# A change to a kernel

A Trainium2 kernel in raw Bass. Each change is traced through the code before it is run; then its result is given, and at the end why.

## The inputs

From the reference program:

~~~python
D_MODEL = 1024
BATCH = 1
SEQ = 256
DEPTH = 2
NSA_HEADS = 8
NSA_KV_GROUPS = 2
NSA_HPG = NSA_HEADS // NSA_KV_GROUPS
NSA_HEAD_DIM = 64
NSA_WIDTH = NSA_HEADS * NSA_HEAD_DIM
NSA_KV_WIDTH = NSA_KV_GROUPS * NSA_HEAD_DIM
NSA_N_KV = 6
CMP_BLOCK = 32
CMP_STRIDE = 16
SEL_BLOCK = 64
SEL_TOP_N = 16
WINDOW = 512
NSA_QBLOCK = 64
POOL_WINDOWS = (2, 4, 8, 16)
POOL_GROUPS = len(POOL_WINDOWS)
POOL_WIDTH = D_MODEL - NSA_WIDTH
POOL_GROUP_DIM = POOL_WIDTH // POOL_GROUPS
A_IN = NSA_WIDTH + NSA_N_KV * NSA_KV_WIDTH + 3 * NSA_HEADS + POOL_WIDTH
GLA_HEADS = 4
GLA_KEY_WIDTH = D_MODEL // 2
GLA_VAL_WIDTH = D_MODEL
GLA_DK = GLA_KEY_WIDTH // GLA_HEADS
GLA_DV = GLA_VAL_WIDTH // GLA_HEADS
GLA_GATE_RANK = 16
GLA_TAU = 16.0
GLA_CHUNK = 64
C_IN = 2 * GLA_KEY_WIDTH + 2 * GLA_VAL_WIDTH + GLA_GATE_RANK
D_FF = 4 * D_MODEL
N_EVEN = (DEPTH + 1) // 2
N_ODD = DEPTH // 2
ALPHA = (2 * DEPTH) ** 0.25
BETA = (8 * DEPTH) ** -0.25
LN_EPS = 1e-5
MASK_VALUE = -1e30
DEPTH_2 = 1
def setup_inputs(seed=0):
    out = dict(first_inputs(seed))
    for name, value in second_inputs(seed + 1).items():
        if name != "x":
            out[name + "_2"] = value
    return out
def setup_inputs(seed=0):
    import zlib
    import numpy as np
    out = dict(_drawn_inputs(seed))
    spreads = {}
    factors = {'a_cmp_pos': 8.0,
     'a_cmp_b1': 21.903,
     'c_gate_b': 5.487,
     'dn_norm_g_2': 2.846,
     'sgu_ln_g_2': 6.026,
     'sgu_ln_b_2': 37.303,
     'spatial_b_2': 2.9,
     'router_group_b_2': 6.204,
     'router_expert_b_2': 32.968,
     'ln2_b_2': 2.858}
    for name, (base, spread) in spreads.items():
        noise = np.random.default_rng([zlib.crc32(name.encode()), seed]).standard_normal(out[name].shape)
        drawn = base * np.exp(spread * noise) if base else spread * noise
        out[name] = __import__('jax').numpy.asarray(drawn.astype(out[name].dtype))
    for name, factor in factors.items():
        out[name] = (out[name] * factor).astype(out[name].dtype)
    return out
~~~

## The kernel

This version passes the check below. Parts that the changes do not touch are left out, as marked.

~~~python
from contextlib import ExitStack
import concourse.bass as bass
from concourse import mybir
ALU = mybir.AluOpType
ACT = mybir.ActivationFunctionType
AX = mybir.AxisListType
F32 = mybir.dt.float32
BF16 = mybir.dt.bfloat16
F32R = mybir.dt.float32r
P = 128
T = 256
TT = T // P
D = 1024
KT = D // P
# ... lines 15 to 29 left out
PER_GROUP = NEXP // GROUPS
SLOT_TILES = GROUPS + 1
VECTORS = 16 * 14
SMALL = 16 * 8
FIRST_SMALL = 16 * 3
LEVELS = 7
BASE = 4
SUB = 1 << BASE
SQ = 32
REP = 4
def build(nc, A, out):
    def bc(ap, shape):
        return ap.broadcast_to(shape)
    with ExitStack() as ctx:
        def sb(name, shape, dt=F32):
            return ctx.enter_context(nc.sbuf_tensor(name, shape, dt))
        sems = {}
        def S(name):
            if name not in sems:
                sems[name] = ctx.enter_context(nc.semaphore(name))
            return sems[name]
# ... lines 51 to 56 left out
        x_hi, x_lo = x_both[:, 0], x_both[:, 1]
# ... lines 58 to 61 left out
        ident = sb("ident", [P, P])
# ... lines 63 to 68 left out
        hmask = sb("hmask", [P, 4])
        vec = sb("vec", [P, P])
# ... lines 71 to 83 stand in the diff
        shifts = sb("shifts", [P, GROUPS, GROUPS])
        start_of = sb("start_of", [P, GROUPS], BF16)
# ... lines 86 to 90 left out
        adt = sb("adt", [P, 2, 8])
        st = sb("st", [P, 96])
# ... lines 93 to 100 stand in the diff
        ring_e = sb("ring_e", [P, PIECE + 64])
        with nc.sbuf_tensor("AR", [P, 15500], F32) as AR:
            pass
        expert = sb("expert", [P, 13584], F32R)
        def carve(off, *dims, p=P):
            n = 1
            for d in dims:
                n *= d
            v = AR[0:p, off:off + n]
            if len(dims) == 1:
                return v
# ... lines 112 to 118 stand in the diff
                        ("b3", 8), ("norm_g", 2),
                        ("dn_g", 1), ("sp_b", 8), ("cmp_b1", 2), ("router_g", 8), ("router_b", 8)):
# ... lines 121 to 127 left out
        a_g = carve(2048, TT, 24)
# ... lines 129 to 138 left out
        a_S = carve(5664, 3, BANK)
# ... lines 140 to 146 stand in the diff
        poolw = carve(13344, 4, P)
# ... lines 148 to 161 left out
        c_k3, c_q3 = carve(12288, 4, P), carve(12800, 4, P)
# ... lines 163 to 170 stand in the diff
        s_WT = s_Bl
# ... lines 172 to 187 left out
        s_abT = carve(11276, T)
        xs_hi, xs_lo = (expert[:, o:o + KT * 3 * P].rearrange("p (k n) -> p k n", k=KT) for o in (0, 3072))
        e_y = [(x_hi[:].rearrange("p (t h) n -> p t h n", t=TT)[:, i].rearrange("p h n -> p (h n)"),
                x_lo[:].rearrange("p (t h) n -> p t h n", t=TT)[:, i].rearrange("p h n -> p (h n)")) for i in range(TT)]
# ... lines 192 to 198 stand in the diff
        e_lg = carve(14608, TT, 20)
# ... lines 200 to 208 left out
        def cols(pre, src, c0, n, first=0):
            for i in range(n):
                c = c0 + W * i
                chunks.append(((pre, first + i), [((0, P), src[:, c:c + W].rearrange("(k p) n -> p k n", p=P), (KT, W))]))
        def paired(pre, src, c0, n, first=0):
# ... lines 214 to 216 left out
        def rowsof(pre, src, r0, n, first=0):
# ... lines 218 to 296 left out
        before = []
# ... lines 298 to 303 left out
        for n, (name, parts) in enumerate(chunks):
# ... lines 305 to 319 left out
        def claim(pe, name, bank):
            n = used[bank]
            used[bank] += 1
            use[name] = bank, n
            if n:
                pe.wait_ge(S(f"evac{bank}"), n)
            return PS[:, bank, :]
        def close(ins, name, chunk=None):
            bank, n = use[name]
            ins.then_inc(S(f"full{bank}"), 1)
            pieces_for[name] = reached[0]
            filled_by[name] = len(filled)
            if chunk is not None:
                release[chunk] = f"full{bank}", n + 1
        def full(eng, name):
            bank, n = use[name]
            eng.wait_ge(S(f"full{bank}"), n + 1)
            return PS[:, bank, :]
        def evacuated(ins, name):
            ins.then_inc(S(f"evac{use[name][0]}"), 1)
# ... lines 340 to 348 left out
        def _(pe):
# ... lines 350 to 376 left out
            def products(out, a_hi, a_lo, b_hi, b_lo, first, last):
                mm(out, a_hi, b_hi, start=first, stop=False, skip_group_check=True)
                mm(out, a_hi, b_lo, start=False, stop=False, skip_group_check=True)
                return mm(out, a_lo, b_hi, start=False, stop=last, skip_group_check=True)
# ... lines 381 to 454 left out
            def with_norm(chunk, bank, l):
# ... lines 456 to 458 left out
                def high(m, b):
# ... lines 460 to 462 left out
                    else:
                        pe.wait_ge(S("x_hi"), l + 1)
# ... lines 465 to 486 left out
            def pair_with_norm(pre, i, l):
# ... lines 488 to 497 left out
                def rounded(t, b):
                    if (t, b) == (0, 1):
                        pe.wait_ge(S("x_hi"), l + 1)
# ... lines 501 to 627 left out
            def last_rows(chunks, k0, pre, ready, ln=None, then=None):
# ... lines 629 to 636 left out
                for half in range(2):
                    for i in range(2):
                        if (half, i) == (1, 1) and ln == 4:
                            routed_transposes(0)
                        elif (half, i) == (1, 1) and ln is not None:
# ... lines 642 to 646 left out
                if ln is not None and then is not None:
# ... lines 648 to 651 left out
            def turned(src, pre):
                ps = claim(pe, pre, nxt(4, 8))
                for m in range(2):
                    for t in range(TT):
# ... lines 656 to 672 stand in the diff
                    ps = claim(pe, (pre, j), 2 + j)
                    for k in (2 * j, 2 * j + 1):
                        for t in range(TT):
                            o = (k - 2 * j) * T + t * P
                            ins = nc.tensor.transpose(ps[:, o:o + P], src[:, t, k * P:(k + 1) * P], ident[:])
                    close(ins, (pre, j))
            def norm_transposes(l, t):
                for b in range(2):
                    pe.wait_ge(S("normed"), 2 * (TT * l + t) + b + 1)
                    for e in range(2):
                        ps = claim(pe, (f"nT{l}", t, b, e), 4 + 2 * b + e)
                        for i in range(2):
                            k = 4 * b + 2 * e + i
                            ins = nc.tensor.transpose(ps[:, i * P:(i + 1) * P], res[:, t, k * P:(k + 1) * P], ident[:])
                        close(ins, (f"nT{l}", t, b, e))
            def routed_transposes(t):
                for half in range(2):
                    read_out(pe, ("m4", t, half))
                for b in range(2):
                    ps = claim(pe, ("rT", t, b), 4 + 2 * t + b)
                    for i in range(4):
                        k = 4 * b + i
# ... lines 695 to 710 stand in the diff
                    pe.wait_ge(S("o_split"), TT + 2 + 4 + 4 + 1 + i)
# ... lines 712 to 847 left out
            pe.wait_ge(S("identity"), 1)
# ... lines 849 to 863 left out
            nc.tensor.transpose(ps[:, 0:P], rows, ident[:])
            ins = nc.tensor.transpose(ps[:, P:2 * P], rowc, ident[:])
# ... lines 866 to 876 left out
            close(ins, "ac1")
# ... lines 878 to 884 stand in the diff
            for g in range(2):
                mm(ps[g * 64:g * 64 + 64, 0:15], w2c[:, 0, :], a_g1[:, g * 15:g * 15 + 15], start=True, stop=True, skip_group_check=True)
            for g in range(2):
                ins = mm(ps[:, P + g * 64:P + g * 64 + 64], a_g1v[:, g].rearrange("p i c -> p (i c)"), w2c[:, 1, :], start=True, stop=True, skip_group_check=True)
# ... lines 889 to 897 stand in the diff
            read_out(pe, "ac2")
# ... lines 899 to 907 left out
            def scores(u):
# ... lines 909 to 912 left out
                mm(ps.rearrange("p (h k) -> p h k", h=nh)[:, :, t * P:nk], identb[:], maskb[:].unsqueeze(1).broadcast_to([P, nh, P]),
# ... lines 914 to 943 left out
            for g in range(2):
                for t in range(TT):
                    ins = nc.tensor.transpose(ps[:, (g * TT + t) * P:(g * TT + t + 1) * P], a_pc[:, t, 4 * g:4 * g + 4].rearrange("p h c -> p (h c)"), ident[:])
# ... lines 947 to 950 left out
            for t in range(TT):
                claim(pe, ("o", t), t)
                for g in range(2):
                    for i in range(4):
                        mm(PS[:, t, i * P:(i + 1) * P], a_vc2[:, i, 64 * g:64 * g + P], a_pcT[:, g, t, :],
                           start=(g + i == 0), stop=False, skip_group_check=True)
            for n, u in enumerate(units):
# ... lines 958 to 960 left out
                if n:
# ... lines 962 to 968 stand in the diff
                    ins = mm(ps[:, (g - 2 * j) * T:(g - 2 * j + 1) * T], poolw[:, g, :], a_r[:, g, :], start=True, stop=True)
# ... lines 970 to 991 left out
            advance(steps)
# ... lines 993 to 1003 stand in the diff
                close(ins, ("gz", t))
# ... lines 1005 to 1083 left out
            def head_transposes(what, hb, t, src):
                ps = claim(pe, (what, hb, t), nxt(0, 6))
                for h in range(4):
                    ins = nc.tensor.transpose(ps[:, h * P:(h + 1) * P], src[:, h, t * P:(t + 1) * P], ident[:])
                close(ins, (what, hb, t))
            def each_turned(name, src, t):
                ps = claim(pe, name, nxt(0, 6))
                for h in range(4):
                    ins = nc.tensor.transpose(ps[:, h * P:(h + 1) * P], src[:, t, h, :], ident[:])
                close(ins, name)
            for hb in range(2):
                if hb == 0:
                    turn[0] += 2
# ... lines 1097 to 1103 stand in the diff
                    advance(steps)
                    steps = pair("k", 0, (nxt(), nxt()))
# ... lines 1106 to 1268 left out
            pe.wait_ge(S("router_sums"), 1)
# ... lines 1270 to 1345 left out
        def _(ve):
            v = nc.vector
            steps = [0]
            def after(ins):
                steps[0] += 1
                ins.then_inc(S("vec_step"), 1)
                ve.wait_ge(S("vec_step"), steps[0])
# ... lines 1353 to 1368 left out
            def split_operand(src, k):
                h, lo = flat(o_hi[:, k:k + 2]), flat(o_lo[:, k:k + 2])
                after(v.tensor_copy(h, src))
                v.tensor_tensor(lo, src, h.bitcast(F32), ALU.subtract).then_inc(S("o_split"), 1)
# ... lines 1373 to 1385 left out
            def normalize(t):
                ve.wait_ge(S("deviation"), n_norm[0] * TT + t + 1)
                after(v.reciprocal(st[:, 16 * t + 15:16 * t + 16], st[:, 16 * t + 14:16 * t + 15]))
                for n in range(2):
                    r = res[:, t, n * BANK:(n + 1) * BANK]
                    v.tensor_scalar(r, r, st[:, 16 * t + 12:16 * t + 13], st[:, 16 * t + 15:16 * t + 16], ALU.subtract, ALU.mult).then_inc(S("normed"), 1)
            def low_half(l, t, b):
# ... lines 1393 to 1395 left out
                else:
                    ve.wait_ge(S("x_hi"), l + 1)
                ks, ts = slice(4 * b, 4 * b + 4), slice(t * P, (t + 1) * P)
                v.tensor_tensor(x_lo[:, ks, ts], n_v[:, ks, ts], x_hi[:, ks, ts].bitcast(F32), ALU.subtract).then_inc(S("x_split"), 1)
            def affine_half(l, t, b):
# ... lines 1401 to 1406 left out
                if (t, b) != (0, 1):
                    read_out(ve, (f"nT{l}", t, b, 1))
                    v.tensor_copy(x_hi[:, ks, ts], n_v[:, ks, ts]).then_inc(S("x_hi_vector"), 1)
            def last_norm(l, alpha):
# ... lines 1411 to 1413 left out
                def centred(t):
                    ve.wait_ge(S("variance"), n_norm[0] * TT + t + 1)
                    for n in range(2):
                        r = half(res, t, n)
                        v.scalar_tensor_tensor(r, r, st[:, 16 * t + 12:16 * t + 13], half(gb, 0, n), ALU.subtract, ALU.mult).then_inc(S("centred"), 1)
# ... lines 1419 to 1459 left out
            for g in range(2):
                v.memset(a_kk[64 * g:64 * g + 64, 1 - g], 0.0)
# ... lines 1462 to 1467 stand in the diff
            v.tensor_copy(w_hi[:, 0, halves[0]], ring[:, 0, halves[0]]).then_inc(S("first_hi"), 1)
            for h in range(2):
                for j in (2 * h, 2 * h + 1):
                    ve.wait_ge(S("x0_hi"), j + 1)
                    ps = full(ve, ("xT", j))
                    evacuated(v.tensor_tensor(flat(x_lo[:, 2 * j:2 * j + 2]), ps, flat(x_hi[:, 2 * j:2 * j + 2]).bitcast(F32), ALU.subtract), ("xT", j))
                ve.wait_ge(S("hi_split" if h else "first_hi"), 1)
                v.tensor_tensor(w_lo[:, 0, halves[h]], ring[:, 0, halves[h]], w_hi[:, 0, halves[h]].bitcast(F32), ALU.subtract)\
                    .then_inc(S("pieces_split" if h else "first_lo"), 1)
            pieces[0] = 1
# ... lines 1478 to 1483 stand in the diff
            ps = bank(("acmp", 0), 1).rearrange("p (v n e) -> p v n e", v=2, e=2)
# ... lines 1485 to 1490 left out
            for kv in range(2):
                for h in range(2):
                    ins = v.tensor_tensor(a_kb[:, kv, 8 * h:8 * h + 8], a_k2[:, kv, :, 8 * h:8 * h + 120].rearrange("q g (c p) -> q p g c", p=8),
                                          posc[:, kv, 8 * h:8 * h + 8].unsqueeze(2).unsqueeze(3).broadcast_to([P, 8, 2, NCMP]), ALU.add)
            ins.then_inc(S("cmp_blocks"), 1)
# ... lines 1496 to 1506 stand in the diff
                v.tensor_copy(a_kc[64 * g:64 * g + 64, g], ps[64 * g:64 * g + 64, 0:NCMP])
            v.memset(a_vc[:, :, 1, :], 0.0)
            ve.wait_ge(S("consts"), 1)
            for g in range(2):
                ins = v.tensor_tensor(a_vc[:, :, 2 * g, :], ps[:, P + 64 * g:P + 64 * g + 64].unsqueeze(1).broadcast_to([P, 4, 64]),
                                      hmask[:].unsqueeze(2).broadcast_to([P, 4, 64]), ALU.mult)
            evacuated(ins, "ac2")
            split_ahead(pieces_for["ag"], 2)
            sc = a_sc[:, :, :, 0:NCMP]
            cmx, csum = a_m[:, 0:16].rearrange("p (t h) -> p t h", t=TT), a_m[:, 16:32].rearrange("p (t h) -> p t h", t=TT)
            def over_c(ap):
                return ap.unsqueeze(3).broadcast_to([P, TT, 8, NCMP])
            ps = bank("asc", 1)[:, 0:256].rearrange("p (t h c) -> p t h c", t=TT, h=4)
            for g in range(2):
                ins = v.tensor_tensor(sc[:, :, 4 * g:4 * g + 4], ps[:, :, :, NCMP * g:NCMP * g + NCMP],
                                      cma[:, :, 0:NCMP].unsqueeze(2).broadcast_to([P, TT, 4, NCMP]), ALU.add)
            evacuated(ins, "asc")
            read("asc", 1)
            after(v.tensor_reduce(cmx, sc, AX.X, ALU.max))
            v.tensor_tensor(sc, sc, over_c(cmx), ALU.subtract).then_inc(S("c_shifted"), 1)
            ve.wait_ge(S("c_exp"), 1)
            after(v.tensor_tensor(sc, sc, cmk[:, :, 0:NCMP].unsqueeze(2).broadcast_to([P, TT, 8, NCMP]), ALU.mult))
            after(v.tensor_reduce(csum, sc, AX.X, ALU.add))
            after(v.tensor_scalar(csum, csum, 1e-30, None, ALU.max))
            after(v.reciprocal(csum, csum))
            read("agT", 1)
# ... lines 1533 to 1539 stand in the diff
                nh = 4 if t == 0 else 2
                m = a_m[:, 32 + 8 * (n % 4):32 + 8 * (n % 4) + nh]
# ... lines 1542 to 1544 left out
                v.tensor_reduce(m, ps, AX.X, ALU.max, negate=True).then_inc(S("maxima"), 1)
            def weigh(n):
# ... lines 1547 to 1554 left out
                v.tensor_tensor(s, s, w.unsqueeze(2).broadcast_to([P, nh, nk]), ALU.mult).then_inc(S("probs"), 1)
# ... lines 1556 to 1574 left out
            def feed_forward(l, ln):
                for c in range(NFF):
# ... lines 1577 to 1583 left out
                    else:
                        for m in range(2):
                            ps = bank(((f"f{l}w1", c), m))
                            ve.wait_ge(S("low_part"), 2 * (l * (NFF - 2) + c - 2) + m + 1)
                            ins = v.tensor_tensor(h[:, m * T:(m + 1) * T], ps[:, 0:T], h[:, m * T:(m + 1) * T], ALU.add)
# ... lines 1589 to 1593 left out
                    v.tensor_tensor(lo, h, hi.bitcast(F32), ALU.subtract).then_inc(S("hidden"), 1)
                layer_norm(ln + 1, ALPHA1)
            ve.wait_ge(S("small"), SMALL)
            def over_n(i):
# ... lines 1598 to 1612 stand in the diff
                evacuated(v.scalar_tensor_tensor(c_la[:, t, :], ps, 0.0, c_t1[:, t, :], ALU.min, ALU.subtract), ("gz", t))
# ... lines 1614 to 1616 left out
            for t in range(TT):
                read(("gb", t))
                ts = slice(t * P, (t + 1) * P)
# ... lines 1620 to 1623 left out
            def to_end(c):
                o = c % 2 * CH + CH - 1
                return c_eb[:, c // 2, :, o:o + 1].broadcast_to([P, 4, CH])
# ... lines 1627 to 1658 left out
            feed_forward(1, 2)
# ... lines 1660 to 1666 stand in the diff
            v.tensor_tensor(y_, s_ab[:, :, 0:8], adt[:, 1:2].broadcast_to([P, TT, 8]), ALU.add).then_inc(S("ab_ready"), 1)
# ... lines 1668 to 1670 left out
            v.tensor_scalar(beta, beta, 1.0, None, ALU.add)
            after(v.scalar_tensor_tensor(y_, y_, 0.0, f_kb, ALU.max, ALU.add))
            v.reciprocal(beta, beta)
            v.scalar_tensor_tensor(g_, y_, -1.0, adt[:, 0:1].broadcast_to([P, TT, 8]), ALU.mult, ALU.mult).then_inc(S("dn_gates"), 1)
# ... lines 1675 to 1677 left out
            for i in range(P // SQ):
                d = slice(SQ * i, SQ * (i + 1))
                ins = v.tensor_copy(unit[d], ident[d, d])
            after(ins)
            def gate_rows(hb):
                for t in range(TT):
                    v.tensor_tensor(s_M[:, 4 * t:4 * t + 4], trif[:].unsqueeze(1).broadcast_to([P, 4, P]),
                                    g_[:, t, 4 * hb:4 * hb + 4].unsqueeze(2).broadcast_to([P, 4, P]), ALU.mult).then_inc(S("gate_rows"), 1)
# ... lines 1686 to 1708 left out
            v.tensor_tensor(f_kd, glast, gcum, ALU.subtract).then_inc(S("gate_diff"), 1)
            for hb in range(2):
# ... lines 1711 to 1767 left out
                for j in range(SUB - 1):
# ... lines 1769 to 1771 left out
                    shape = [P, 2, SUB // REP, SUB - 1 - j]
# ... lines 1773 to 1844 left out
            for i in range(4):
# ... lines 1846 to 1850 left out
                v.tensor_tensor(y, y, sg, ALU.add).then_inc(S("y_rows"), 1)
                if i % 2:
                    for j in (i - 1, i):
                        ps = bank(("yT", j)).rearrange("p (k t) -> p k t", k=4)
                        ve.wait_ge(S("y_hi"), j + 1)
                        ks, ts = slice(4 * (j // 2), 4 * (j // 2) + 4), slice(j % 2 * P, (j % 2 + 1) * P)
                        evacuated(v.tensor_tensor(o_lo[:, ks, ts], ps, o_hi[:, ks, ts].bitcast(F32), ALU.subtract), ("yT", j))
                        read_out(ve, ("yT", j))
                        v.memset(cst[:, 2:3], 0.0).then_inc(S("o_split"), 1)
# ... lines 1860 to 1866 stand in the diff
                    b = slice(n * BANK, (n + 1) * BANK)
                    v.scalar_tensor_tensor(xt[:, t, b], res[:, t, b], st[:, 16 * t + 12:16 * t + 13], gb[:, 0, b], ALU.subtract, ALU.mult)\
                        .then_inc(S("r_centred"), 1)
            def scaled(t):
                ve.wait_ge(S("deviation"), n_norm[0] * TT + t + 1)
                after(v.reciprocal(st[:, 16 * t + 15:16 * t + 16], st[:, 16 * t + 14:16 * t + 15]))
                for n in range(2):
                    ve.wait_ge(S("r_centred"), 2 * t + n + 1)
                    x = xt[:, t, n * BANK:(n + 1) * BANK]
                    ins = v.scalar_tensor_tensor(x, x, st[:, 16 * t + 15:16 * t + 16], gb[:, 1, n * BANK:(n + 1) * BANK], ALU.mult, ALU.add)
                ins.then_inc(S("xt_ready"), 1)
            def low_rows(t):
                ve.wait_ge(S("r_hi"), t + 1)
                v.tensor_tensor(r_lo[t], xt[:, t], r_hi[t].bitcast(F32), ALU.subtract).then_inc(S("r_split"), 1)
# ... lines 1881 to 1883 left out
                evacuated(v.scalar_tensor_tensor(e_lg[:, t], ps, st[:, 16 * t + 15:16 * t + 16], w_c[:], ALU.mult, ALU.add), ("rl", t))
# ... lines 1885 to 1921 left out
            v.tensor_reduce(first[:], largest, AX.X, ALU.max).then_inc(S("first_known"), 1)
# ... lines 1923 to 1937 left out
            def low_half(h):
# ... lines 1939 to 1942 left out
                v.tensor_tensor(lo, r, w.bitcast(F32), ALU.subtract).then_inc(S("pieces_split" if h else "first_low"), 1)
# ... lines 1944 to 1954 left out
            v.tensor_tensor(sm(12, 1), sm(10, 1), sm(6, 1), ALU.subtract).then_inc(S("router_arg"), 1)
# ... lines 1956 to 1965 left out
            v.tensor_tensor(e_cl[:, :, 1], sm(8), e_cl[:, :, 0].bitcast(F32), ALU.subtract).then_inc(S("combined"), 1)
# ... lines 1967 to 2011 left out
        def _(act):
            a = nc.scalar.activation
            steps = [0]
            def after(ins):
                steps[0] += 1
                ins.then_inc(S("act_step"), 1)
                act.wait_ge(S("act_step"), steps[0])
            pieces = [0]
            def split_ahead(n, ahead=PARTS - 1):
                while pieces[0] < min(n + ahead, len(split)):
# ... lines 2022 to 2027 left out
                    a(w_hi[:, m % PARTS], ring_at(index[split[m]]), ACT.Copy).then_inc(S("hi_split"), 1)
# ... lines 2029 to 2049 left out
            def direct_half(l, t, b, ahead=0):
                affine_half(l, t, b, x_hi, ahead).then_inc(S("x_hi_direct"), 1)
            def plain_half(l, t, b):
                evacuated(affine_half(l, t, b, n_v), (f"nT{l}", t, b, 0))
            def layer_norm(l, last=False):
# ... lines 2055 to 2057 left out
                if not last:
# ... lines 2059 to 2062 left out
                    a(x_hi[:, 4:8, 0:P], n_v[:, 4:8, 0:P], ACT.Copy).then_inc(S("x_hi"), 1)
# ... lines 2064 to 2072 left out
            for h in range(2):
                for j in (2 * h, 2 * h + 1):
                    ps = full(act, ("xT", j))
                    a(flat(x_hi[:, 2 * j:2 * j + 2]), ps, ACT.Copy).then_inc(S("x0_hi"), 1)
            half = slice(PIECE // 2, PIECE)
            arrived(act, split[0])
            a(w_hi[:, 0, half], ring[:, 0, half], ACT.Copy).then_inc(S("hi_split"), 1)
            pieces[0] = 1
            def queries(j, ahead):
                ps = bank(("aq", j), ahead).rearrange("p (m t) -> p m t", m=2)
                for half in range(2):
                    ins = a(a_q[64 * j:64 * j + 64, half::2], ps[64 * half:64 * half + 64], ACT.Copy, scale=64.0 ** -0.5)
                evacuated(ins, ("aq", j))
            def pool_input(j):
                ps = bank(("au", j), 1)
# ... lines 2088 to 2095 stand in the diff
            ps = bank("ac1", 1)
            read_out(act, "vec")
            a(a_g1, ps[0:64, 0:30], ACT.Gelu_apprx_tanh, bias=col("cmp_b1", 0)[0:64])
            for g in range(2):
                ins = a(a_g1v[:, g, :, 0:NCMP], ps[64:P, 30 + g * NCMP:30 + (g + 1) * NCMP].unsqueeze(1).broadcast_to([64, 4, NCMP]),
                        ACT.Gelu_apprx_tanh, bias=col("cmp_b1", 1)[64:P])
# ... lines 2102 to 2116 stand in the diff
            for t in range(TT):
                ins = a(a_v[t][:, :, 0:3:2, :], ps[:, t * T:(t + 1) * T].rearrange("p (a g n) -> p a g n", a=2, g=2), ACT.Copy)
# ... lines 2119 to 2138 left out
            for t in range(TT):
                ps = bank(("o", t)).rearrange("p (i q) -> p i q", i=4)
                a(o_hi[:, 0:4, t * P:(t + 1) * P], ps, ACT.Copy).then_inc(S("attn_hi"), 1)
# ... lines 2142 to 2148 left out
            def feed_forward(l, ln):
# ... lines 2150 to 2154 left out
                for c in range(2, NFF):
                    for m in range(2):
# ... lines 2157 to 2159 left out
                        a(f_h[:, c % 4, m * T:(m + 1) * T], ps[:, T:], ACT.Copy).then_inc(S("low_part"), 1)
# ... lines 2161 to 2227 left out
            def squares(what, hb, n, src, sums):
                if n >= 2:
                    bank((what, hb, n - 2), 1)
                a(flat(s_sq[:, n % 2]), flat(src), ACT.Square).then_inc(S(sums), 1)
# ... lines 2232 to 2240 left out
            def delta_norm(hb):
# ... lines 2242 to 2246 left out
                for j in range(2):
                    k = 4 * hb + 2 * j
                    act.wait_ge(S("dn_gated"), 4 * hb + 2 + j + 1)
                    a(flat(o_hi[:, k:k + 2]), flat(s_on[:, 2 * j:2 * j + 2]), ACT.Copy).then_inc(S("dn_hi"), 1)
# ... lines 2251 to 2354 left out
            for i in range(4):
                read(("gd", i))
                g = flat(s_gd[:, 2 * i:2 * i + 2])
                a(g, g, ACT.Sigmoid).then_inc(S("gd_gate"), 1)
            split_ahead(pieces_for[("uv", 2)], PARTS)
            for i in range(4):
                read(("gs", i))
                g = flat(s_gs[:, 2 * i:2 * i + 2])
                a(g, g, ACT.Sigmoid).then_inc(S("gs_gate"), 1)
# ... lines 2364 to 2367 left out
            for j in range(4):
                ps = bank(("gT", j))
                a(flat(x_hi[:, 2 * j:2 * j + 2]), ps, ACT.Copy).then_inc(S("gated_hi"), 1)
            for j in range(4):
                ps = bank(("yT", j)).rearrange("p (k t) -> p k t", k=4)
                a(o_hi[:, 4 * (j // 2):4 * (j // 2) + 4, j % 2 * P:(j % 2 + 1) * P], ps, ACT.Copy).then_inc(S("y_hi"), 1)
            def turned_half(t, b):
                ps = full(act, ("rT", t, b)).rearrange("p (k n) -> p k n", k=KT // 2)
                evacuated(a(e_xT[:, KT // 2 * b:KT // 2 * (b + 1), t * P:(t + 1) * P], ps, ACT.Copy), ("rT", t, b))
            def rounded_r(t):
# ... lines 2378 to 2384 stand in the diff
            turned_half(0, 0)
# ... lines 2386 to 2388 left out
            full(act, ("m4", 1, 1))
# ... lines 2390 to 2395 left out
            def rounded_half(chunk, h):
                w, r = (x.rearrange("p (u k n) -> p u k n", u=2, n=W)[:, :, 2 * h:2 * h + 2]
                        for x in (w_hi[:, part[chunk] % PARTS], ring_at(index[chunk])))
                a(w, r, ACT.Copy).then_inc(S("hi_split" if h else "first_high"), 1)
# ... lines 2400 to 2422 left out
            def hidden_high(e):
                for s in tiles_of(e):
                    ps = bank(("hT", e, s))[:, 0:T].rearrange("p (k n) -> p k n", k=2)
                    c = slice(parity(e, s) * P, parity(e, s) * P + P)
                    a(e_hi[:, :, c], ps, ACT.Copy).then_inc(S("expert_hi"), 1)
            def rows_high(e):
                for s in tiles_of(e):
                    for half in range(2):
                        ps = bank(("y", s, half))
                        a(e_y[s][0][:, half * BANK:(half + 1) * BANK], ps, ACT.Copy).then_inc(S("expert_rows"), 1)
# ... lines 2433 to 2452 left out
            a(e_hi, ps, ACT.Copy).then_inc(S("expert_hi"), 1)
# ... lines 2454 to 2456 left out
        def _(pool):
            gp = nc.gpsimd
            steps = [0]
            def after(ins):
                steps[0] += 1
                ins.then_inc(S("pool_step"), 1)
                pool.wait_ge(S("pool_step"), steps[0])
# ... lines 2464 to 2466 left out
            def load_affine(n, rows=gb):
                for i in range(2):
                    gp.dma_start(rows[:, i, :], AFF[n][i].unsqueeze(0).broadcast_to([P, D])).then_inc(S("affine"), 16)
# ... lines 2470 to 2476 left out
            gp.tensor_copy(identb[:], ident[:]).then_inc(S("identity"), 1)
# ... lines 2478 to 2492 left out
            gp.tensor_scalar(cma[:], cmk[:], -1.0, -NEG, ALU.add, ALU.mult).then_inc(S("consts"), 1)
# ... lines 2494 to 2518 left out
            for g, src in enumerate((ub, uc, ub, uc)):
                ins = gp.tensor_tensor(a_r[:, g], src[:, g, 16:E], a_rc[:, g], ALU.mult)
            after(ins)
            gp.tensor_tensor(a_r, a_r, ua[:, :, 16:E], ALU.subtract).then_inc(S("pooled"), 1)
            def affine(n, l):
                for t in range(TT):
# ... lines 2525 to 2528 left out
                    after(gp.tensor_tensor(xt[:, t, :], res[:, t, :], gb[:, 0, :], ALU.mult))
                    gp.tensor_tensor(xt[:, t, :], xt[:, t, :], gb[:, 1, :], ALU.add).then_inc(S("xt_ready"), 1)
                if n + 1 < len(AFF) and l != 3:
                    pool.wait_ge(S("xt_ready"), (l + 1) * TT)
                    load_affine(n + 1)
# ... lines 2534 to 2541 stand in the diff
            affine(3, 3)
            def bmask(ap):
                return ap.unsqueeze(1).broadcast_to([P, 4, P])
            for hb in range(2):
                for t in range(TT):
                    pool.wait_ge(S("decay_exp"), hb * TT + t + 1)
                    gp.tensor_tensor(s_DT[:, t], s_D[:, t], bmask(trif[:]), ALU.mult).then_inc(S("decay_masked"), 1)
                pool.wait_ge(S("convolved"), 6 * (hb + 1))
                gp.memset(s_Ti, 0.0).then_inc(S("inverse_zero"), 1)
                for l in range(BASE, LEVELS):
                    for t in range(TT):
                        read_out(pool, ("at", hb, t))
                        if l > BASE:
                            full(pool, ("Yl", hb, l - 1, t))
                        gp.tensor_tensor(s_Bl[:, t], s_B[:, t], bmask(lvl[:, l - BASE]), ALU.mult).then_inc(S("level_mask"), 1)
            pool.wait_ge(S("o_split"), TT + 2 + 4 + 4)
            load_affine(4, res)
            gp.dma_start(u_w, A["spatial_w_2"][0].rearrange("g t s -> t g s")).then_inc(S("sp_w"), 16)
# ... lines 2560 to 2568 left out
        def _(sp):
            for t in range(TT):
                sp.dma_start(xt[:, t], A["x"][0, t * P:(t + 1) * P, :]).then_inc(S(f"x_in{t}"), 16)
            def load_vectors():
                sp.wait_ge(S("rows_zero"), 1)
                loads = []
                def load(dst, src):
                    loads.append(sp.dma_start(dst, src).then_inc(S("vectors"), 16))
# ... lines 2577 to 2589 left out
            def load_small():
                def load(dst, src, done="small"):
                    sp.dma_start(dst, src).then_inc(S(done), 16)
# ... lines 2593 to 2605 left out
            def load_expert(what, e, k0, kn, ring_part, first_group):
                group = (first_group + e // PER_GROUP) % GROUPS
                src = A[f"expert_w_{what}_2"][0][bass.ds(group * PER_GROUP + e % PER_GROUP, 1)]
# ... lines 2609 to 2617 left out
            small = load_small()
            for n, (name, parts) in enumerate(chunks):
                if n == RING:
                    load_vectors()
                if n >= RING:
# ... lines 2623 to 2625 left out
                    else:
                        sp.wait_ge(S(f"full{cmp_used[0]}"), cmp_used[1] + 1)
                if n == 0:
                    (_, src, _), = parts
                    for h, name in enumerate(("first_weights", "weights0")):
                        dst = ring[:, 0, h * PIECE // 2:(h + 1) * PIECE // 2].rearrange("p (k n) -> p k n", n=W)
                        sp.dma_start(dst, src[:, h * KT // 2:(h + 1) * KT // 2, :]).then_inc(S(name), 16)
# ... lines 2633 to 2640 left out
                for where, src, (k, c) in parts:
# ... lines 2642 to 2646 left out
                    sp.dma_start(dst, src).then_inc(S(f"weights{slots[n]}"), 16)
# ... lines 2648 to 2673 left out
~~~

## The check

Each version is built for the chip and then run in the instruction-level simulator with its race detector on. The run must end, and the outputs must be finite and agree with the reference within bounds. A version can fail by a data race, a semaphore race, a deadlock, NaN or inf, wrong values, a read of memory that it has not written, or a refusal by the build. The simulator fills memory that was never written with NaN and refuses most reads of bytes that still belong to an earlier tile. The race detector takes semaphore waits and drains, with what follows from them, as order. Queue order serves between TensorE's matmuls and transposes, except in the row-tile case below; on another engine it does not order a compute instruction's write after an earlier compute instruction's read, whatever the distance. It also counts as data races, when nothing orders them, two engines on one PSUM bank and 32-partition quadrant, reads included; two matmuls from different row tiles of one tiling mode into one bank and quadrant; and two Pool instructions in which different Q7 cores both read or both write the same 16 partitions, the cores being counted from each operand's start partition. A wait on an engine's compute instruction covers its earlier compute instructions. Most reads of SBUF or PSUM bytes last written under another tensor's name are refused, padding included.

## Change 1, to the kernel above

~~~diff
--- before.py
+++ after.py
@@ -71,13 +71,13 @@
         cw = sb("cw", [P, P])
         w2c = sb("w2c", [CH, 2, 64])
         posc = cw[:, 96:P].rearrange("p (v k) -> p v k", v=2)
-        NARROW = {"wga": (0, 24), "wsm": (192, 16), "wsm2": (320, 16)}
-        NARROW_PARTS = (slice(0, 320), slice(320, 448))
-        w_rt = sb("w_rt", [P, KT, 20])
+        NARROW = {"wga": (0, 24, 0), "wsm": (192, 16, 16), "wsm2": (320, 16, 16)}
+        w_rt_wide = sb("w_rt", [P, KT * 20 + 12])
+        w_rt = w_rt_wide[:, 0:KT * 20].rearrange("p (k n) -> p k n", k=KT)
         w_rc = sb("w_rc", [P, 2, 20])
         w_c = sb("w_c", [P, 20])
         def narrow_view(t, name):
-            o, n = NARROW[name]
+            o, n, _ = NARROW[name]
             return t[:, o:o + KT * n].rearrange("p (k n) -> p k n", n=n)
         slot_no = sb("slot_no", [P, SLOT_TILES * P])
         counts = sb("counts", [P, 2, GROUPS])
@@ -93,8 +93,9 @@
         cst = sb("cst", [P, 4])
         s_ab = sb("s_ab", [P, TT, 16])
         s_sc = sb("s_sc", [P, 8, TT, 8])
-        sb("spacer", [P, 56])
-        with nc.sbuf_tensor("n_hi", [P, 448], F32R) as n_hi, nc.sbuf_tensor("n_lo", [P, 448], F32R) as n_lo, \
+        stack = sb("stack", [P, 32])
+        sb("spacer", [P, 12])
+        with nc.sbuf_tensor("narrow", [P, 896], F32) as narrow, \
                 nc.sbuf_tensor("s_vn", [P, 4, P], F32) as s_vn, nc.sbuf_tensor("trif", [P, P], F32) as trif, \
                 nc.sbuf_tensor("lvl", [P, LEVELS - BASE, P], BF16) as lvl, nc.sbuf_tensor("unit", [P, SQ], F32) as unit:
             pass
@@ -112,7 +113,6 @@
             names = "abcd"[:len(dims)]
             kw = {names[i]: dims[i] for i in range(len(dims) - 1)}
             return v.rearrange(f"p ({' '.join(names)}) -> p {' '.join(names)}", **kw)
-        narrow = carve(7200, 448)
         wsm, wsm2, wga = (narrow_view(narrow, name) for name in ("wsm", "wsm2", "wga"))
         VEC = {}
         for name, n in (("pool_scale", 4), ("g0", 8), ("g2", 8), ("b0", 8), ("b2", 8), ("g1", 8), ("g3", 8), ("b1", 8),
@@ -140,7 +140,7 @@
         a_T = carve(7200, 3, BANK)
         a_m = carve(8736, 64)
         a_ci = carve(8800, 16)
-        a_gT = carve(8800, T)
+        a_gT = carve(7200, T)
         a_rc = carve(9056, 4, T)
         a_u = [carve(10080 + i * 1088, 4, 16 + T) for i in range(3)]
         a_r = a_rc
@@ -163,8 +163,8 @@
         c_rs = carve(8192, 4, T)
         c_at = carve(10240, TT, 4, P)
         c_S = carve(11264, 4, T)
-        c_a = carve(14336, T, p=17)
-        gw2 = carve(14592, 512, p=17)
+        c_a = carve(14336, T)
+        gw2 = carve(14592, 512)
         s_q, s_k, s_v = carve(0, 4, T), carve(1024, 4, T), carve(2048, 4, T)
         s_o, s_on = s_q, s_k
         s_Bl, s_M = carve(1024, TT, 4, P), carve(2048, 8, P)
@@ -192,7 +192,7 @@
         e_y += [(expert[:, o:o + D], expert[:, o + D:o + 2 * D]) for o in (6144, 8192, 10240)]
         e_P = expert[:, 8192:9472].rearrange("p (t n) -> p t n", t=TT)
         e_xT = carve(10240, KT, T)
-        e_lT = carve(14864, P, p=20)
+        e_lT = carve(14864, P)
         e_PT = expert[:, 12288:13568].rearrange("p (s n) -> p s n", s=SLOT_TILES)
         e_cl = expert[:, 13568:13584].rearrange("p (t a e) -> p t a e", t=TT, a=2)
         e_sg, e_h = carve(13584, 2, T), carve(14096, 2, T)
@@ -656,17 +656,26 @@
                         ins = nc.tensor.transpose(ps[:, m * T + t * P:m * T + (t + 1) * P], src[:, t * T + m * P:t * T + (m + 1) * P], ident[:])
                 close(ins, pre)
             def with_x(ps, name):
-                pe.wait_ge(S("narrow_split"), 1 if name == "wga" else 2)
-                o, n = NARROW[name]
-                for k in range(KT):
-                    c = slice(o + k * n, o + k * n + ps.shape[0])
-                    ins = products(ps, n_hi[:, c], n_lo[:, c], x_hi[:, k, :], x_lo[:, k, :], k == 0, k == KT - 1)
+                if name == "wga":
+                    pe.wait_ge(S("first_small"), FIRST_SMALL)
+                else:
+                    pe.wait_ge(S("small"), SMALL)
+                o, n, back = NARROW[name]
+                for i in range(2):
+                    for x in (x_hi, x_lo):
+                        for q in range(4):
+                            k = 4 * i + q
+                            c = o + k * n - back
+                            ins = mm(ps[32 * q:32 * q + 32, 0:T], narrow[:, c:c + 32], x[:, k, :].bitcast(F32), start=i == 0 and x is x_hi,
+                                     stop=i == 1 and x is x_lo, skip_group_check=True)
                 return ins
+            def summed(ps, parts, t, o, n):
+                return mm(ps, parts[:, t * P:(t + 1) * P], stack[:, o:o + n], start=True, stop=True)
             def by_tokens(src, n, raw, pre, lo=0):
                 read_out(pe, raw)
                 ps = claim(pe, pre, nxt(lo, 8))
                 for t in range(TT):
-                    ins = nc.tensor.transpose(ps[:, t * 32:t * 32 + n], src[0:n, t * P:(t + 1) * P], ident[0:n, 0:n])
+                    ins = summed(ps[:, t * 32:t * 32 + n], src, t, 16, n)
                 close(ins, pre)
             def transposes(src, pre):
                 for j in range(4):
@@ -695,16 +704,18 @@
                         ins = nc.tensor.transpose(ps[:, i * P:(i + 1) * P], by_k(res[:, t])[:, k, :], ident[:])
                     close(ins, ("rT", t, b))
             def router_logits(t):
-                ps = claim(pe, ("lT", t), 0)[0:20, 0:P]
+                ps = claim(pe, ("lT", t), 0)
                 for b in range(2):
                     read_out(pe, ("rT", t, b))
-                    for k in range(4 * b, 4 * b + 4):
-                        ins = mm(ps, w_rt[:, k, :], e_xT[:, k, t * P:(t + 1) * P], start=k == 0, stop=k == KT - 1)
+                    for q in range(4):
+                        k = 4 * b + q
+                        ins = mm(ps[32 * q:32 * q + 32, 0:P], w_rt_wide[:, 20 * k:20 * k + 32], e_xT[:, k, t * P:(t + 1) * P],
+                                 start=b == 0, stop=b == 1, skip_group_check=True)
                 close(ins, ("lT", t))
             def logits_by_token(t):
                 read_out(pe, ("lT", t))
                 ps = claim(pe, ("rl", t), 1)
-                close(nc.tensor.transpose(ps[:, 0:20], e_lT, ident[0:20, 0:20]), ("rl", t))
+                close(summed(ps[:, 0:20], e_lT, 0, 0, 20), ("rl", t))
             def sums_to_router():
                 n = [None] * 4
                 for i in (1, 2, 3):
@@ -878,7 +889,7 @@
             cmp_used.extend(use["ac1"])
             advance(steps)
             ps = claim(pe, "ag", nxt())
-            ins = with_x(ps[:, 0:T], "wga")
+            ins = with_x(ps, "wga")
             close(ins, "ag")
             read_out(pe, "ac1")
             ps = claim(pe, "ac2", nxt())
@@ -889,9 +900,10 @@
             close(ins, "ac2")
             by_feature("ak")
             read_out(pe, "ag")
+            pe.wait_ge(S("stacked"), 1)
             ps = claim(pe, "agT", nxt())
             for t in range(TT):
-                ins = nc.tensor.transpose(ps[:, t * P:(t + 1) * P], a_gT[:, t * P:(t + 1) * P], ident[:])
+                ins = summed(ps[:, t * P:t * P + 24], a_gT, t, 0, 24)
             close(ins, "agT")
             for j in range(2):
                 read_out(pe, ("aq", j))
@@ -962,7 +974,7 @@
                     values(units[n - 1], n - 1)
             values(units[-1], len(units) - 1)
             pe.wait_ge(S("pooled"), 1)
-            pe.wait_ge(S("narrow_split"), 2)
+            pe.wait_ge(S("small"), SMALL)
             for j in range(2):
                 ps = claim(pe, ("ap", j), nxt(4, 8))
                 for g in (2 * j, 2 * j + 1):
@@ -993,11 +1005,11 @@
             turn[0] += 1
             by_feature(("gq", 0))
             ps = claim(pe, "ga", nxt())
-            ins = with_x(ps[0:16, 0:T], "wsm")
+            ins = with_x(ps, "wsm")
             close(ins, "ga")
             by_feature(("gq", 1))
             read_out(pe, "ga")
-            pe.wait_ge(S("gate_w"), 32)
+            pe.wait_ge(S("gate_w"), 80)
             for t in range(TT):
                 ps = claim(pe, ("gz", t), nxt())
                 ins = mm(ps, c_a[:, t * P:(t + 1) * P], gw2, start=True, stop=True)
@@ -1097,7 +1109,7 @@
                     steps = pair("q", 0, (0, 2))
                     advance(steps, 16)
                     ps = claim(pe, "abT", nxt())
-                    ins = with_x(ps[0:16, 0:T], "wsm2")
+                    ins = with_x(ps, "wsm2")
                     close(ins, "abT")
                     advance(steps, 4)
                     by_tokens(s_abT, 16, "abT", "ab")
@@ -1462,6 +1474,7 @@
                 v.memset(a_kc[64 * g:64 * g + 64, 1 - g], 0.0)
             for t in range(TT):
                 v.memset(a_v[t][:, :, 1, :], 0.0)
+            v.memset(w_rt_wide[:, KT * 20:], 0.0)
             v.memset(a_u[0][:, :, 0:16], 0.0).then_inc(S("vec_consts"), 1)
             halves = [slice(h * PIECE // 2, (h + 1) * PIECE // 2) for h in range(2)]
             ve.wait_ge(S("first_weights"), 16)
@@ -1478,6 +1491,8 @@
             for j in range(4):
                 read_out(ve, ("xT", j))
             v.memset(cst[:, 2:3], 0.0).then_inc(S("x_split"), 4)
+            ve.wait_ge(S("identity"), 1)
+            v.tensor_reduce(stack[:], ident[:].rearrange("p (q r) -> p r q", q=4), AX.X, ALU.add).then_inc(S("stacked"), 1)
             ps = bank("vec")
             v.tensor_copy(vec[:], ps[:, 0:P])
             evacuated(v.tensor_copy(cw[:], ps[:, P:2 * P]), "vec")
@@ -1496,11 +1511,6 @@
             split_ahead(pieces_for[("aq", 1)])
             ve.wait_ge(S("win_counts"), 1)
             v.reciprocal(a_rc[:, :, 0:16], a_rc[:, :, 0:16]).then_inc(S("win_recip"), 1)
-            def narrow_low(n):
-                c = NARROW_PARTS[n]
-                ve.wait_ge(S("narrow_hi"), n + 1)
-                v.tensor_tensor(n_lo[:, c], narrow[:, c], n_hi[:, c].bitcast(F32), ALU.subtract).then_inc(S("narrow_split"), 1)
-            narrow_low(0)
             split_ahead(pieces_for["ag"], 1)
             ps = bank("ac2", 1)
             for g in range(2):
@@ -1533,7 +1543,6 @@
             gates = a_g.rearrange("p t (h b) -> p t h b", b=3)
             after(v.tensor_tensor(csum, csum, gates[:, :, :, 0], ALU.mult))
             v.tensor_tensor(a_pc[:, :, :, 0:NCMP], sc, over_c(csum), ALU.mult).then_inc(S("cprobs"), 1)
-            narrow_low(1)
             units = [(t, g, a, h) for t in range(TT) for g in range(2) for a in range(2) for h in range(1 + t)]
             def maxima(n):
                 t, g, a, h = units[n]
@@ -1598,15 +1607,15 @@
                 r0, n = VEC["router_b" if i else "router_g"]
                 return vec[:, r0:r0 + n].unsqueeze(2).broadcast_to([P, KT, 20])
             b_part = s_vn[:].rearrange("p a b -> p (a b)")[:, 0:KT * 20].rearrange("p (k n) -> p k n", k=KT)
-            after(v.tensor_tensor(b_part, w_rt[:], over_n(1), ALU.mult))
+            after(v.tensor_tensor(b_part, w_rt, over_n(1), ALU.mult))
             v.tensor_reduce(w_rc[:, 0], b_part.rearrange("p k n -> p n k"), AX.X, ALU.add)
-            after(v.tensor_tensor(w_rt[:], w_rt[:], over_n(0), ALU.mult))
-            v.tensor_reduce(w_rc[:, 1], w_rt[:].rearrange("p k n -> p n k"), AX.X, ALU.add).then_inc(S("router_sums"), 1)
+            after(v.tensor_tensor(w_rt, w_rt, over_n(0), ALU.mult))
+            v.tensor_reduce(w_rc[:, 1], w_rt.rearrange("p k n -> p n k"), AX.X, ALU.add).then_inc(S("router_sums"), 1)
             feed_forward(0, 0)
             ve.wait_ge(S("x_split"), 12)
-            after(v.memset(c_a, 1.0))
             ps = bank("ga")
-            evacuated(v.tensor_copy(c_a[0:16, :], ps[0:16, 0:T]), "ga")
+            after(v.tensor_copy(c_a, ps[:, 0:T]))
+            evacuated(v.memset(c_a[0:1], 1.0), "ga")
             for t in range(TT):
                 ps = bank(("gz", t))
                 ve.wait_ge(S("softplus"), t + 1)
@@ -1660,7 +1669,7 @@
             beta, g_, gcum, glast, f_kd, e_g, f_kb, y_ = (s_sc[:, i] for i in range(8))
             v.memset(s_raw[:, :, :, 0:3], 0.0).then_inc(S("raw_pad"), 1)
             ps = bank("abT", 1)
-            evacuated(v.tensor_copy(s_abT[0:16], ps[0:16, 0:T]), "abT")
+            evacuated(v.tensor_copy(s_abT, ps[:, 0:T]), "abT")
             ps = bank("ab", 0)
             evacuated(v.tensor_copy(s_ab[:], ps[:, 0:64].rearrange("p (t c) -> p t c", t=TT)[:, :, 0:16]), "ab")
             read("ab", 0)
@@ -1860,7 +1869,7 @@
             ps = full(ve, "rc")[:, 0:40].rearrange("p (a n) -> p a n", a=2)
             after(v.tensor_tensor(w_c[:], ps[:, 0], brt[:], ALU.add))
             after(v.tensor_scalar(w_rc[:, 1], ps[:, 1], 1.0 / D, None, ALU.mult))
-            evacuated(v.tensor_tensor(w_rt[:], w_rt[:], w_rc[:, 1:2].broadcast_to([P, KT, 20]), ALU.subtract), "rc")
+            evacuated(v.tensor_tensor(w_rt, w_rt, w_rc[:, 1:2].broadcast_to([P, KT, 20]), ALU.subtract), "rc")
             def centred(t):
                 ve.wait_ge(S("variance"), n_norm[0] * TT + t + 1)
                 for n in range(2):
@@ -2088,8 +2097,6 @@
                 evacuated(a(a_u[0][:, 2 * j:2 * j + 2, 16:16 + T], ps.rearrange("p (a b) -> p a b", a=2), ACT.Copy), ("au", j))
             queries(0, 2)
             split_ahead(pieces_for[("acmp", 0)])
-            act.wait_ge(S("first_small"), FIRST_SMALL)
-            a(n_hi[:, NARROW_PARTS[0]], narrow[:, NARROW_PARTS[0]], ACT.Copy).then_inc(S("narrow_hi"), 1)
             queries(1, 2)
             act.wait_ge(S("vec_consts"), 1)
             pool_input(0)
@@ -2102,15 +2109,14 @@
             evacuated(ins, "ac1")
             pool_input(1)
             ps = bank("ag")
-            evacuated(a(a_gT, ps[:, 0:T], ACT.Sigmoid), "ag")
+            evacuated(a(a_gT, ps[:, 0:T], ACT.Copy), "ag")
             ps = bank("ak", 1).rearrange("p (a t) -> p a t", a=2)
             for g in range(2):
                 ins = a(a_kk[64 * g:64 * g + 64, g], ps[64 * g:64 * g + 64], ACT.Copy)
             evacuated(ins, "ak")
             ps = bank("agT", 1)
-            evacuated(a(a_g, ps[:, 0:TT * P].rearrange("p (t n) -> p t n", t=TT)[:, :, 0:24], ACT.Copy), "agT")
+            evacuated(a(a_g, ps[:, 0:TT * P].rearrange("p (t n) -> p t n", t=TT)[:, :, 0:24], ACT.Sigmoid), "agT")
             act.wait_ge(S("small"), SMALL)
-            a(n_hi[:, NARROW_PARTS[1]], narrow[:, NARROW_PARTS[1]], ACT.Copy).then_inc(S("narrow_hi"), 1)
             act.wait_ge(S("c_shifted"), 1)
             a(a_sc[:, :, :, 0:NCMP], a_sc[:, :, :, 0:NCMP], ACT.Exp).then_inc(S("c_exp"), 1)
             ps = bank("av", 1)
@@ -2378,7 +2384,7 @@
                 act.wait_ge(S("xt_ready"), 4 * TT + t + 1)
                 a(r_hi[t], xt[:, t], ACT.Copy).then_inc(S("r_hi"), 1)
             def logits_out(t):
-                evacuated(a(e_lT, full(act, ("lT", t))[0:20, 0:P], ACT.Copy), ("lT", t))
+                evacuated(a(e_lT, full(act, ("lT", t))[:, 0:P], ACT.Copy), ("lT", t))
             split_ahead(pieces_for[("m4", 0, 0)], 0)
             a(cst[:, 3:4], cst[:, 0:1], ACT.Sqrt)
             deviation(0)
@@ -2534,8 +2540,11 @@
             pool.wait_ge(S("hidden"), 2)
             affine(0, 0)
             pool.wait_ge(S("x_split"), 12)
-            gp.dma_start(gw2[0:16, :], A["c_gate_w2"][0]).then_inc(S("gate_w"), 16)
-            gp.dma_start(gw2[16:17, :], A["c_gate_b"]).then_inc(S("gate_w"), 16)
+            gp.memset(gw2, 0.0).then_inc(S("gate_zero"), 1)
+            pool.wait_ge(S("gate_zero"), 1)
+            for q in range(4):
+                gp.dma_start(gw2[32 * q + 16:32 * q + 32, :], A["c_gate_w2"][0]).then_inc(S("gate_w"), 16)
+            gp.dma_start(gw2[0:1, :], A["c_gate_b"]).then_inc(S("gate_w"), 16)
             affine(1, 1)
             pool.wait_ge(S("hidden"), NFF + 2)
             affine(2, 2)
~~~

### Trace

1. The diff, in order.
 - `NARROW` gains a back-offset. `w_rt` becomes a view of a `[P, 172]` tensor, and `stack [P, 32]` is new.
 - `spacer` shrinks from 56 to 12. `narrow [P, 896]` replaces `n_hi` and `n_lo` and leaves AR 7200.
 - `a_gT` moves from 8800 to 7200. `c_a`, `gw2` and `e_lT` widen to 128 partitions.
 - `with_x` and `router_logits` write four 32-partition groups. `summed` replaces three transposes.
 - PE waits change: `first_small`, `small`, `stacked`, and `gate_w` at 80.
 - Vector gains a tail memset and the `stack` reduction, loses `narrow_low`, and widens `c_a` and `s_abT`.
 - Scalar loses both `n_hi` copies, and the Sigmoid moves behind the token sum.
 - Pool zeroes `gw2`, then issues five DMAs.

2. Layout. `w_rt` grows by 12 words, `stack` takes 32 and `spacer` takes 12; the former spacer was 56, so 12+32+12 = 56. `narrow` at 896 equals 448+448. `ring_e` overlays the tensors of this `with` as before. Net growth in declared words is zero.

3. Does `wga` read unloaded columns? For k=7, c = 168 and the slice is 168:200, which includes eight `wsm` columns. PE waits only `S("first_small"), FIRST_SMALL`. The load lines are left out, but the removed Scalar copy read `narrow[:, 0:320]` behind exactly that wait in the passing version, so those loads cover 0:320. The slice lies inside.

4. The other slices. `wsm`: c = 176+16k, so k=0 reads 176:208 and k=7 reads 288:320. `wsm2`: k=0 reads 304:336, k=3 reads 352:384, k=7 reads 416:448. In both, the wanted 16 columns land in rows 16 to 31 of each group. Both wait for `small` at 128. No slice reaches the unwritten half of `narrow`.

5. PSUM flags in `with_x`. Order: i=0 with x_hi, q=0..3, `start=True`; i=0 with x_lo, no start; then i=1 twice. Each q writes its own quadrant, and the Trainium skill's PSUM page says `first_mm` clears the bank only on the quadrants written. Quadrant 0 thus starts once for k=0 and keeps accumulating at k=4. Quadrant 3 does the same with k=3 and 7. All operands use K=128, so there is one row tile, and the output starts 0/32/64/96 are legal column tiles. Both operands are F32, `x_hi` and `x_lo` by bitcast. The value is w·(hi+lo), at least as accurate as the three products.

6. Is `stack` right? `"p (q r) -> p r q"` with q=4 and the sum over the innermost dim gives 1 where p mod 32 = r. `summed` contracts 128 partitions: output column j adds rows o+j, 32+o+j, 64+o+j, 96+o+j. Gates use o=0, n=24; small projections o=16, n=16; router o=0, n=20. Unwanted rows are finite, being products of loaded weights, so zero coefficients remove them. Output `[128 tokens, n]` matches what the evacuations slice.

7. Ordering of `stack`. Vector waits `identity` at 1, incremented by Pool's `identb` copy, which reads `ident`; that covers its writer. The increment to `stacked` stands before Vector's `bank("vec")`. PE waits `stacked` before `agT`; `by_tokens` and the router follow in PE's stream. Vector reaches the reduction after `xT`, which itself needs PE beyond `identity`, so no circle forms.

8. `a_gT` at 7200:7456. Formerly `narrow` held 7200:7648 until Scalar's second copy, after the `agT` evacuation, so no other tensor was live there then. `a_T` also starts at 7200; its writer lines are left out. It holds attention-unit data, and a writer that waits for a PE result of those units covers the earlier `agT` matmuls. PE reads `a_gT` after `read_out(pe, "ag")`. Sigmoid after the sum equals sigmoid of the logits; all rows of PSUM copied by Scalar were written by the four groups.

9. What did the removed waits carry? PE's wait on `narrow_split` 1 implied Vector's memsets of the padded operands. `ac2` reads `a_g1v`; Scalar waits `vec_consts` before writing it and PE waits Scalar's `ac1` evacuation, so the memsets remain covered. `w2c` under `first_small` or otherwise gets the same wait from PE's `with_x`. The wait before the pool product becomes `small`, which covers `poolw`, while `a_r` has `pooled`. Scalar's own `small` wait stays, and Vector waits `small` before `w_rt`.

10. The gate. Pool waits `x_split` 12, memsets `gw2`, waits `gate_zero` 1, then issues DMAs into rows 16:32, 48:64, 80:96, 112:128, plus row 0: five times 16 is 80, matching PE. The memset and row-0 bias do not overlap with the weight rows. Vector copies `ps` to `c_a` on 128 partitions, `after` orders it, then `memset(c_a[0:1], 1.0)` carries the evacuation of `ga`. Row 0 contributes the bias; rows 1:16, 32:48, 64:80, 96:112 meet zeros. Rows 32q+16+j meet weight row j, so the partial sums add through the second matmul. Correct.

11. Widened partitions. Could another tensor own the upper partitions of 14336:15104, 11276:11532 or 14864:14992? Some carve lines are left out; a full-height tensor live there would already collide with rows 0:16 in the passing version, and the starts of the accesses keep the same waits. Printed neighbours: `e_lg` ends at 14648, `e_h` at 14608, both below 14864.

12. Router. `20k:20k+32` gives 0:32 for k=0, 60:92 for k=3, 140:172 for k=7, the tensor's exact end. Tail 160:172 is zeroed by Vector before `vec_consts`; PE's `router_sums` wait covers it. Each q starts at b=0 and accumulates k=4+q at b=1. `e_lT` takes 128 written rows, and the sum reads residues 0 to 19. `w_rt` as a view accepts the rearranges and broadcasts shown.

13. `abT`: four groups are written, `s_abT` is copied whole, and `by_tokens` waits through `read_out(pe, raw)`. Outputs sit at columns 0:16 and 32:48, and Vector reads those only.

14. Weighing. No fault has been found. The riskiest access is the `wga` k=7 slice into `wsm` columns, closed by the `first_small` wait that formerly guarded `narrow[:, 0:320]`; next is `a_gT` sharing bytes with `a_T`. The forecast is a pass, with the left-out carve and load lines as residual risk.

Verdict before the run: it passes the check (chance of passing: 85 in 100).

### Result

The version passed the check. It also gave the right result on a Trainium2 chip.

## Why change 1 passed

A near version failed with a data race:

~~~text
RaceCondition: Single-core race (core 0)
WRITE(AR) without proper synchronization with prior op READ(AR) which is Pool instruction #33, but this WRITE is only synchronized with Pool instructions through #9.
Prior Instruction I-11093 :  PL TensorCopy out=[dt.float32@AR_set+9056:[[15500, 128], [1, 16]]] in=[dt.int32@AR_set+8800:[[15500, 128], [1, 16]]]  update:S[pool_step]++1
Current Instruction I-9526 : ACT Activation wait:S[full0]>=2 out=[dt.float32@AR_set+8800:[[15500, 128], [1, 256]]] in=[dt.float32@PS_set:[[4096, 128], [1, 256]], 0, 1, 0] func=ActivationFunctionType.Copy  update:S[evac0]++1
~~~

From that version to this one:

~~~diff
--- before.py
+++ after.py
@@ -141,5 +141,5 @@
         a_m = carve(8736, 64)
         a_ci = carve(8800, 16)
-        a_gT = carve(8800, T)
+        a_gT = carve(7200, T)
         a_rc = carve(9056, 4, T)
         a_u = [carve(10080 + i * 1088, 4, 16 + T) for i in range(3)]
~~~

The place most likely to break is the gate evacuation into `a_gT`. At 8800 it shares bytes with `a_ci = carve(8800, 16)`. The near version's message names the pair: Pool's TensorCopy reads 8800 and writes 9056, where `a_rc` starts. Scalar's Copy writes 256 columns at 8800, behind `full0` only and ordered with Pool only through #9.

The old kernel had the same overlap. PE's gate product waited `narrow_split`, and Vector gave that increment in `narrow_low(0)`, after `ve.wait_ge(S("win_counts"), 1)` and the reciprocal over `a_rc[:, :, 0:16]`. Pool's read was therefore probably ordered before Scalar's write; the `win_counts` increment is left out. The change removes `narrow_low`, and PE now waits `first_small`, a load semaphore that says nothing of this read by Pool.

`a_gT = carve(7200, T)` keeps it right: 7200:7456 misses `a_ci` at 8800:8816. Those bytes are free because `narrow` has left AR. `a_T` starts there too; its writers are left out, and the race detector accepted the run. The deciding rule comes from the message and the check: a write needs synchronization with an earlier read on another engine.

The trace in hindsight. The forecast was right. Step 8 decided it only in part: it checked the new home of `a_gT` at 7200 but never asked what the old one at 8800 shared with `a_ci`. Step 9 asked what the removed waits carried and listed the memsets, but left out Pool's read through `win_counts`, the one link whose loss forces the move. Step 14 ranks `a_gT` second and only for `a_T`. Step 10 is false where it says that the memset does not overlap with the weight rows: `gp.memset(gw2, 0.0)` covers all 128 partitions, and the `gate_zero` wait is what orders it before the five DMAs. Step 8 ends the life of the old `narrow` too early: Vector's `narrow_low(1)` read its columns 320:448 after Scalar's second copy. Neither error changes the forecast. Steps 3, 8, 9 and 11 rest partly on left-out load, carve and writer lines. The pass settles the simulator's doubts about `a_T` and the widened partitions; the separate chip result shows correct output.

To carry over. When a change removes a wait on an intermediate stage, list every earlier wait of the engine that signalled it, and check each buffer sharing bytes with what the waiting side and its followers write next.
